# A change to a kernel

A Trainium2 kernel in raw Bass. Each change is traced through the code before it is run; then its result is given, and at the end why.

## The inputs

From the reference program:

~~~python
D_MODEL = 2048
BATCH = 1
SEQ = 256
DEPTH = 1
ATTN_HEADS = 8
ATTN_HEAD_DIM = 128
ATTN_WIDTH = ATTN_HEADS * ATTN_HEAD_DIM
DILATED_PATTERNS = ((128, 1), (512, 4), (2048, 16))
Q_BLOCK = 128
ROPE_THETA = 500000.0
ROT_DIM = ATTN_HEAD_DIM // 4
HGRN_HEADS = 8
HGRN_EXPAND = 128
HGRN_HEAD_V = 128
HGRN_KEY_WIDTH = HGRN_HEADS * HGRN_EXPAND
HGRN_VAL_WIDTH = HGRN_HEADS * HGRN_HEAD_V
HGRN_CHUNK = 64
MIX_WIDTH = ATTN_WIDTH + HGRN_VAL_WIDTH
IN_WIDTH = 3 * ATTN_WIDTH + 2 * HGRN_KEY_WIDTH + 2 * HGRN_VAL_WIDTH
D_FF = 5632
CONV_WIDTH = 3
N_MOD = 6
EPS = 1e-6
kernel_name = "hybrid_dilated_swa_hgrn2_convffn_adaln"
_drawn_inputs = setup_inputs
def setup_inputs(seed: int = 0) -> dict:
    key = jax.random.key(seed)
    ks = jax.random.split(key, 16)
    f32 = jnp.float32
    nrm = lambda k, shape, s: jax.random.normal(k, shape, f32) * s
    x = jax.random.normal(ks[0], (BATCH, SEQ, D_MODEL), f32)
    c = jax.random.normal(ks[1], (BATCH, D_MODEL), f32)
    offset = jax.random.randint(ks[2], (BATCH, 1), 0, 1024, dtype=jnp.int32)
    positions = offset + jnp.arange(SEQ, dtype=jnp.int32)[None, :]
    return {
        "x": x,
        "c": c,
        "positions": positions,
        "w_ada": nrm(ks[3], (DEPTH, D_MODEL, N_MOD * D_MODEL), 0.5 * D_MODEL ** -0.5),
        "b_ada": nrm(ks[4], (DEPTH, N_MOD * D_MODEL), 0.01),
        "norm1_w": 1.0 + nrm(ks[5], (DEPTH, D_MODEL), 0.02),
        "w_in": nrm(ks[6], (DEPTH, D_MODEL, IN_WIDTH), D_MODEL ** -0.5),
        "lb_logits": nrm(ks[7], (DEPTH + 1, HGRN_KEY_WIDTH), 0.5),
        "gnorm_w": 1.0 + nrm(ks[8], (DEPTH, HGRN_HEAD_V), 0.02),
        "w_out": nrm(ks[9], (DEPTH, MIX_WIDTH, D_MODEL), MIX_WIDTH ** -0.5),
        "norm2_w": 1.0 + nrm(ks[10], (DEPTH, D_MODEL), 0.02),
        "w_up": nrm(ks[11], (DEPTH, D_MODEL, 2 * D_FF), D_MODEL ** -0.5),
        "conv_w": nrm(ks[12], (DEPTH, CONV_WIDTH, 2 * D_FF), CONV_WIDTH ** -0.5),
        "conv_b": nrm(ks[13], (DEPTH, 2 * D_FF), 0.01),
        "w_down": nrm(ks[14], (DEPTH, D_FF, D_MODEL), D_FF ** -0.5),
        "final_norm_w": 1.0 + nrm(ks[15], (D_MODEL,), 0.02),
    }
def setup_inputs(seed=0):
    import zlib
    import numpy as np
    out = dict(_drawn_inputs(seed))
    spreads = {}
    factors = {'b_ada': 5.189,
     'norm1_w': 8.0,
     'lb_logits': 7.013,
     'gnorm_w': 8.0,
     'norm2_w': 8.0,
     'conv_b': 39.506,
     'final_norm_w': 7.547}
    for name, (base, spread) in spreads.items():
        noise = np.random.default_rng([zlib.crc32(name.encode()), seed]).standard_normal(out[name].shape)
        drawn = base * np.exp(spread * noise) if base else spread * noise
        out[name] = __import__('jax').numpy.asarray(drawn.astype(out[name].dtype))
    for name, factor in factors.items():
        out[name] = (out[name] * factor).astype(out[name].dtype)
    return out
~~~

## The kernel

This version passes the check below. Parts that the changes do not touch are left out, as marked.

~~~python
from contextlib import ExitStack
import numpy as np
import concourse.bass as bass
from concourse import mybir
F32 = mybir.dt.float32
F32R = mybir.dt.float32r
U8 = mybir.dt.uint8
I32 = mybir.dt.int32
ALU = mybir.AluOpType
ACT = mybir.ActivationFunctionType
AX = mybir.AxisListType
P = 128
SEQ, D, FF = 256, 2048, 5632
KT = D // P
TB = SEQ // P
HEADS, DH = 8, 128
# ... lines 17 to 20 left out
SCALE = DH ** -0.5
UW = 512
UK = 2
RING = 4
AHEAD = RING
AW = D // 2
# ... lines 27 to 35 left out
EARLY = 3
CHUNKS, CT = 4, 4
PER_CHUNK = 2 * EARLY
EARLY_UNITS = CHUNKS * PER_CHUNK
BANK = [(2, 0, 4)[n] if n < EARLY else n % 2 * 2 for n in range(NG)]
def unit_of(u):
    if u < EARLY_UNITS:
        return u % PER_CHUNK // 2, u // PER_CHUNK * 2 + u % 2
# ... lines 44 to 50 stand in the diff
HGRN_AT = [8 * (3 + hd) for hd in range(HEADS)]
ATT_AT = (72, 81, 90, 91, 98, 99, 106, 107)
ATT_S = (7, 7, 5, 7, 5, 7, 5, 7)
# ... lines 54 to 59 left out
def piece_steps():
    at = [EARLY_UNITS - 4 + k for k in range(4)]
# ... lines 62 to 65 left out
    for n in range(11, 14):
        at += [8 * n + k for k in (0, 1, 2, 3, 4, 5, 6)]
    return at + [OUT0 + k for k in range(25)]
# ... lines 69 to 75 stand in the diff
FINAL_DVE = ((0, slice(0, 768)), (0, slice(768, 1536)), (0, slice(1536, D)), (1, slice(1536, D)))
FINAL_ACT = ((1, slice(0, 768)), (1, slice(768, 1536)))
class Phase:
# ... lines 79 to 97 left out
class Steps:
    def __init__(self, eng, sem):
        self.eng, self.sem, self.n, self.base = eng, sem, 0, 0
    def do(self, ins):
        ins.then_inc(self.sem, 1)
        self.n += 1
    def wait(self, but=0):
        self.eng.wait_ge(self.sem, self.base + self.n - but)
    def then(self, ins):
        self.do(ins)
        self.wait()
# ... lines 109 to 113 left out
def constants():
    t, s = np.arange(P)[:, None], np.arange(P)[None, :]
    def mult(d):
# ... lines 117 to 125 left out
def build(nc, x, c, positions, w_ada, b_ada, norm1_w, w_in, lb_logits, gnorm_w, w_out,
          norm2_w, w_up, conv_w, conv_b, w_down, final_norm_w, tab_f32, tab_lv, out):
    w_in, w_out, w_up, w_down, w_ada = (w.rearrange("o k n -> (o k) n") for w in (w_in, w_out, w_up, w_down, w_ada))
    x_tok = x.rearrange("o (b p) d -> p (o b) d", p=P)
    out_tok = out.rearrange("o (b p) d -> p (o b) d", p=P)
    x1_dram = nc.dram_tensor("x1_spill", (P, TB, D), F32, kind="Internal").ap()
    with ExitStack() as ctx:
        def at(off, name, shape, dt=F32):
            return nc.alloc_sbuf_tensor_at(name, [P] + shape, dt, offset=BASE + off)
        def sem(name):
            return ctx.enter_context(nc.semaphore(name))
        BASE = 16512
        K = 1024
# ... lines 139 to 142 left out
        xT = at(16 * K, "xT", [KT, SEQ])
        h = at(64 * K, "h", [KT, 2, SEQ], F32R)
        xr = at(64 * K, "xr", [TB, D])
        g2b = at(80 * K, "g2b", [D])
        fnb = at(88 * K, "fnb", [D])
        Z = 96 * K
        pc = at(Z, "pc", [PC_RING, 2, CT * P])
# ... lines 150 to 156 stand in the diff
        proj = at(Z, "proj", [40, SEQ])
        gtok = at(Z + 16 * K, "gtok", [TB, HEADS * DH])
        vtok = at(Z + 40 * K, "vtok", [TB, 2 * HEADS * DH])
# ... lines 160 to 167 left out
        cosr = at(Z + 86 * K + 512, "cosr", [SEQ])
        sinr = at(Z + 87 * K + 512, "sinr", [SEQ])
# ... lines 170 to 193 left out
        Q = Z + 104 * K
        ident = at(Q, "ident", [P])
        ones = at(Q + 512, "ones", [P])
        evt = at(Z + 111 * K + 864 - 4 * K, "evt", [4, SEQ])
        lvl = at(Z + 111 * K + 864 - 4 * K, "lvl", [LEVELS, P])
        NPRM = 65 + 4 * 88
        prm = at(Q + K, "prm", [NPRM])
# ... lines 201 to 204 left out
        n1w, n2w, lbl = prm[:, 16:32], prm[:, 32:48], prm[:, 48:64]
        gn = prm[:, 64:65]
        cw, cb = prm[:, 65:65 + 264], prm[:, 65 + 264:65 + 352]
        csilu = small[:, 0:16]
        A1, B1, A2, B2 = (small[:, 16 + 16 * j:32 + 16 * j] for j in range(4))
        lb, one_lb, lbm = small[:, 80:88], small[:, 88:96], small[:, 96:104]
        lbe = small[:, 104:120]
        ss, rstd = small[:, 120:122], small[:, 122:124]
# ... lines 213 to 215 left out
        epsc = small[:, 130:131]
        epsq = small[:, 131:132]
        oss, ord_ = small[:, 138:154], small[:, 154:170]
        ssg = small[:, 170:178].rearrange("p (b g) -> p b g", b=TB)
        spare = small[:, 178:179]
        ssf = small[:, 179:187].rearrange("p (b g) -> p b g", b=TB)
        sparef = small[:, 187:188]
        b_shift, b_scale = small[:, 192:208], small[:, 208:224]
        gcol, acol = small[:, 224:240], small[:, 240:244]
        bank = ctx.enter_context(nc.psum_tensor("bank", [P, 8, 512], F32))
# ... lines 226 to 231 stand in the diff
        s_x = sem("s_x")
        s_xre = sem("s_xre")
        s_w = [sem(f"s_w{j}") for j in range(RING)]
# ... lines 235 to 241 stand in the diff
        s_a = [sem(f"s_a{j}") for j in range(RING)]
        s_hi = sem("s_hi")
        s_lo = sem("s_lo")
# ... lines 245 to 252 left out
        s_redc = sem("s_redc")
# ... lines 254 to 259 left out
        s_prmT = sem("s_prmT")
        s_prm = sem("s_prm")
        s_csilu = sem("s_csilu")
        s_lbd = sem("s_lbd")
        s_lbe = sem("s_lbe")
        s_lb = sem("s_lb")
        s_ms = sem("s_ms")
        s_rt = sem("s_rt")
        s_xT = sem("s_xT")
        s_xTc = sem("s_xTc")
        s_ht = sem("s_ht")
        s_hhi = sem("s_hhi")
        s_h = sem("s_h")
        s_ang = sem("s_ang")
        s_cs = sem("s_cs")
# ... lines 275 to 298 left out
        s_row = sem("s_row")
# ... lines 300 to 341 left out
        def _(sp):
            def load_first(i):
                if i >= PC_RING:
                    if i - PC_RING in PC_OF_PE:
                        sp.wait_ge(s_pcp, PC_OF_PE.index(i - PC_RING) + 1)
                    else:
                        sp.wait_ge(s_pcd, PC_OF_DVE.index(i - PC_RING) + 1)
                ch, row = i // KT * CT * P, i % KT * P
                src = w_ada[row:row + P, 0:2 * D].rearrange("p (m n) -> p m n", m=2)[:, :, ch:ch + CT * P]
                sp.dma_start(pc[:, i % PC_RING], src).then_inc(s_pc[i % PC_RING], 16)
            def load(v, src):
                if v >= RING:
                    sp.wait_ge(s_lo, v - RING + 1)
                sp.dma_start(wraw[:, v % RING], src.rearrange("(k p) n -> p k n", p=P)).then_inc(s_w[v % RING], 16)
            def load_piece(p):
                mod, half = HALVES[p // 16]
                row = p % 16 * P
                if p < RING:
                    sp.wait_ge(s_h, KT)
                sp.wait_ge(s_ada, p + 1)
                sp.dma_start(araw[:, p % RING],
                             w_ada[row:row + P, mod * D + half * AW:mod * D + (half + 1) * AW]).then_inc(s_a[p % RING], 16)
            def load_in(v):
                n, j = unit_of(v)
# ... lines 366 to 384 stand in the diff
                    load_piece(p)
                    p += 1
                if v < PROJ_UNITS:
                    load_in(v)
# ... lines 389 to 391 left out
            def load_unit(w, unit, slot, k0, col):
                sp.wait_ge(s_lo, unit + (1 - RING))
                src = w[k0:k0 + UK * P, bass.ds(col, UW)].rearrange("(k p) n -> p k n", p=P)
                sp.dma_start(wraw[:, slot], src).then_inc(s_w[slot], 16)
            def load_ada(number, slot, mod, row, half):
                sp.wait_ge(s_ada, number + 1)
                src = w_ada[bass.ds(row, P), mod * D + half * AW:mod * D + (half + 1) * AW]
                sp.dma_start(araw[:, slot], src).then_inc(s_a[slot], 16)
# ... lines 400 to 421 left out
        def _(gp):
# ... lines 423 to 460 left out
            for s in range(UP0):
# ... lines 462 to 474 left out
                if s == 115:
                    gp.wait_ge(s_ao, HEADS)
                    gp.dma_start(x1[:], x_tok).then_inc(s_xre, 16)
                if s == SUM_AT[5] + 3:
                    gp.wait_ge(s_col, 6)
                    init_acc(acc_g2[:], G2, s_accg)
            gp.wait_ge(s_h, 2 * KT)
            gp.dma_start(x1_dram, x1[:]).then_inc(s_spill, 16)
            gp.wait_ge(s_spill, 16)
            gp.wait_ge(s_pe, DOWN.pe0)
            gp.dma_start(xr[:], x1_dram).then_inc(s_xr, 16)
            gp.dma_start(fnb[:], final_norm_w.rearrange("(o d) -> o d", o=1).to_broadcast([P, D])).then_inc(s_xr, 16)
# ... lines 487 to 501 stand in the diff
                    act.wait_ge(s_pe, ready)
# ... lines 503 to 550 stand in the diff
                for q in range(2):
                    src = ps[BANK[n] + q]
                    if name in ("hi", "av"):
                        col = (name == "av") * HEADS * DH + g * UW
                        act.activation(vtok[:, q, col:col + UW], src, ACT.Copy).then_inc(s_ev, 1)
                    elif name == "hg":
                        act.activation(gtok[:, q, g * UW:(g + 1) * UW], src, ACT.Silu).then_inc(s_ev, 1)
                    else:
                        first = SLOT[name] + 4 * g + 2 * q
                        func = {"hq": ACT.Silu, "hf": ACT.Sigmoid, "aq": ACT.Copy, "ak": ACT.Copy}[name]
                        act.activation(proj[:, first:first + 2, :], src.rearrange("p (a t) -> p a t", a=2), func).then_inc(s_ev, 1)
            def x1_squares(g, b):
# ... lines 563 to 565 left out
                act.activation(x1sq[:], x1[:, b, g * UW:(g + 1) * UW], ACT.Square, accum_out=ssg[:, b, g:g + 1]).then_inc(s_x1sq, 1)
            def x1_columns(g):
                for q in range(2):
                    act.wait_ge(s_x1T, 2 * g + q + 1)
                    act.activation(x1T[:, 4 * g + 2 * q:4 * g + 2 * q + 2, :],
                                   ps[4 + 2 * (g % 2) + q].rearrange("p (a t) -> p a t", a=2), ACT.Copy).then_inc(s_x1Tc, 1)
            def gate_diagonals(q):
# ... lines 573 to 575 left out
                for e in range(4):
                    act.activation(gdiag[:, e], ident[:], ACT.Copy, scale=gcol[:, 4 * q + e:4 * q + e + 1]).then_inc(s_gdiag, 1)
            for s in range(PER_CHUNK * (CHUNKS - 1), UP0):
                v = s + AHEAD
                if s < UP0 - 1:
                    hi_part(v % RING, (v // RING + 1) * 16, s + 1)
# ... lines 582 to 587 stand in the diff
                    if s == GATE_AT[q] + 1:
                        act.wait_ge(s_gate, q + 1)
                        if q == 0:
                            act.wait_ge(s_cross, HEADS)
                        act.activation(g1b[:, q * UW:(q + 1) * UW], ps[GATE_BANK[q]], ACT.Copy).then_inc(s_g1, 1)
                        if q < 3:
                            gate_diagonals(q + 1)
                for hd in range(HEADS):
                    s0 = HGRN_AT[hd]
                    if s == s0 - 1:
# ... lines 598 to 600 left out
                        else:
                            act.wait_ge(s_lb, 1)
                        sig = proj[:, HF + hd, :]
                        act.activation(decays(0), sig.rearrange("p (n c) -> p n c", c=2), ACT.Identity,
                                       bias=lb[:, hd:hd + 1], scale=one_lb[:, hd:hd + 1]).then_inc(s_tot, 1)
                    if s == s0:
# ... lines 607 to 609 left out
                        act.activation(ks[:, 0].rearrange("p (n c) -> p n c", c=2), decays(0), ACT.Identity,
                                       bias=ones[:, 0:1], scale=-1.0).then_inc(s_ks, 1)
                    elif s == s0 + 9:
                        act.wait_ge(s_mB, hd + 1)
                        for b in range(TB):
                            for r0, w, col in ((0, 32, 0), (64, 32, 0), (0, 64, 1)):
                                src = ps[5][r0:r0 + w, (2 * col + b) * P + r0 + w:(2 * col + b) * P + r0 + 2 * w]
                                act.activation(amat[r0:r0 + w, b * P + r0 + w:b * P + r0 + 2 * w], src, ACT.Copy).then_inc(s_mC, 1)
                        act.wait_ge(s_cross, hd + 1)
                        act.activation(amat[:, 2 * P:], ps[6][:, 0:P], ACT.Copy).then_inc(s_crossC, 1)
                    elif s == s0 + 11:
                        act.wait_ge(s_o, hd + 1)
                        st.wait()
                        for b in range(TB):
                            st.do(act.activation(osq[:, b], ps[6][:, b * P:(b + 1) * P], ACT.Square,
# ... lines 625 to 631 stand in the diff
                    buf, s0 = ATT_BUF[a], ATT_AT[a]
                    before = [e for e in range(a) if ATT_BUF[e] == buf]
                    if s == s0 + 2:
# ... lines 635 to 637 left out
                        act.activation(prob[buf][:, 0:P], smask[buf][:, 0:P], ACT.Exp, bias=mx[buf][:, 0:1],
                                       scale=SCALE, accum_out=den[buf][:, 0:1]).then_inc(s_prob, 1)
                        act.activation(prob[buf][:, P:], smask[buf][:, P:], ACT.Exp, bias=mx[buf][:, 1:2],
                                       scale=SCALE, accum_out=den[buf][:, 1:2]).then_inc(s_prob, 1)
                    elif s == s0 + 4:
                        act.wait_ge(s_rden, a + 1)
                        act.activation(prob[buf][:, 0:P], prob[buf][:, 0:P], ACT.Copy, scale=rden[buf][:, 0:1]).then_inc(s_pn, 1)
                        act.activation(prob[buf][:, P:], prob[buf][:, P:], ACT.Copy, scale=rden[buf][:, 1:2]).then_inc(s_pn, 1)
                    elif s == s0 + 6:
# ... lines 647 to 649 left out
                        act.activation(probT[buf][:], ps[ATT_S[a]][:, 0:3 * P], ACT.Copy).then_inc(s_pTc, 1)
                    elif s == s0 + 8:
                        act.wait_ge(s_ao, a + 1)
                        act.activation(mhi_a[:, a, :], ps[ATT_O[a]][:, 0:SEQ], ACT.Copy).then_inc(s_amh, 1)
                for half, at_, banks in ((0, 107, (0, 1)), (1, 115, (5, 7))):
                    if s == at_:
                        for q in range(2):
                            act.wait_ge(s_yT, 2 * half + q + 1)
                            act.activation(mhi_h[:, 4 * half + 2 * q:4 * half + 2 * q + 2, :],
                                           ps[banks[q]].rearrange("p (a t) -> p a t", a=2), ACT.Identity,
                                           scale=gn).then_inc(s_hmh, 1)
                for g in range(3):
# ... lines 662 to 668 stand in the diff
            x1_squares(3, 0)
            x1_squares(3, 1)
            act.wait_ge(s_ssum, 1)
            act.activation(rstd, ss, ACT.Sqrt, bias=epsc, scale=1.0 / D).then_inc(s_rt, 1)
# ... lines 673 to 675 left out
            for k in range(KT):
                act.wait_ge(s_ht, KT + k + 1)
                act.activation(h[:, k, 0, :], htmp[:, k % 2], ACT.Identity, bias=B2[:, k:k + 1]).then_inc(s_hhi, 1)
# ... lines 679 to 714 left out
            for g in range(ph.groups):
                for j in range(AHEAD, ph.units + AHEAD):
                    if g == 0 and j == AHEAD:
                        act.wait_ge(s_convg, 11)
                        act.activation(evt[:], bank[:, 4:8, 256:512], ACT.Copy).then_inc(s_evt, 1)
# ... lines 720 to 722 left out
                    if g == 0 and j == AHEAD + 5:
                        act.wait_ge(s_prod, 11)
                        act.activation(act_hi[:, NF - 4:, :], up[:], ACT.Copy).then_inc(s_acthi, 1)
                    if g and j == AHEAD + 2:
                        final_squares(g - 1)
                    if g == 3 and j == AHEAD + 4:
                        act.activation(sparef, epsc, ACT.Sqrt).then_inc(s_sprf, 1)
            final_squares(3)
            act.wait_ge(s_xsum, 1)
            act.activation(rstd, ss, ACT.Sqrt, bias=epsc, scale=1.0 / D).then_inc(s_rt, 1)
            act.wait_ge(s_rs, 1)
            for n, (b, cols) in enumerate(FINAL_ACT):
                act.activation(xr[:, b, cols], xr[:, b, cols], ACT.Copy, scale=ss[:, b:b + 1]).then_inc(s_fina, 1)
                act.wait_ge(s_fina, n + 1)
# ... lines 737 to 760 stand in the diff
                                     csilu[:, r:r + 1], start=(r == PE_TILES[c][0] and k == 0), stop=False,
                                     skip_group_check=True)
                last.then_inc(s_pcp, 1)
            def chunk_columns(c):
                pe.wait_ge(s_pcd, sum(i < (c + 1) * KT for i in PC_OF_DVE))
                for k in range(2 * CT):
                    last = pe.matmul(ps[6 + c % 2][:, k:k + 1], acc_c[:, c % 2, k * P:(k + 1) * P], ones[:, 0:1],
# ... lines 768 to 786 stand in the diff
            def channel_unit(n, j, slot):
                for f in range(4):
                    out = ps[BANK[n] + f // 2][:, f % 2 * SEQ:(f % 2 + 1) * SEQ]
                    cols = slice(f * P, (f + 1) * P)
                    for k in range(UK):
# ... lines 792 to 795 left out
                        last = pe.matmul(out, wlo[:, slot, k, cols], h[:, kk, 0, :], start=False, stop=(kk == KT - 1),
# ... lines 797 to 908 left out
            def gate_rows(q):
                pe.wait_ge(s_gdiag, 4 * q + 4)
                if q == 0:
                    pe.wait_ge(s_mB, HEADS)
                elif q == 1:
                    pe.wait_ge(s_oc, HEADS)
                else:
                    pe.wait_ge(s_amix, q + 1)
                pe.matmul(ps[GATE_BANK[q]], ones[:], gdiag[:].rearrange("p e t -> p (e t)"), start=True, stop=True).then_inc(s_gate, 1)
            def x1_transposes(g):
                if g < 2:
                    pe.wait_ge(s_amix, HEADS)
# ... lines 921 to 924 left out
                for b in range(TB):
                    pe.wait_ge(s_x1, 2 * g + b + 1)
                    for k in range(4):
                        col = k % 2 * SEQ + b * P
                        ins = pe.transpose(ps[4 + 2 * (g % 2) + k // 2][:, col:col + P],
                                           x1[:, b, (4 * g + k) * P:(4 * g + k + 1) * P], ident[:])
                        if b and k % 2:
# ... lines 932 to 938 stand in the diff
                        scores_a(hd)
                    elif s == HGRN_AT[hd] + 7:
                        scores_b(hd)
                    elif s == HGRN_AT[hd] + 10:
                        hgrn_out(hd)
                for a in range(HEADS):
# ... lines 945 to 958 left out
                elif s == 114:
                    pe.wait_ge(s_pTc, HEADS)
                    hgrn_transposes(1, (5, 7))
            for u in range(PROJ_UNITS):
# ... lines 963 to 966 left out
                if n < EARLY:
                    pe.wait_ge(s_h, UK * (j + 1))
                if GROUPS[n][0] in ("hi", "av", "hg"):
                    token_unit(BANK[n], j, u % RING, lambda kk, tok: h[:, kk, 0, tok], lambda kk, tok: h[:, kk, 1, tok], j * UK)
                else:
# ... lines 972 to 980 stand in the diff
                return (mhi_a if kk < HEADS else mhi_h)[:, kk % HEADS, tok]
            def mix_lo(kk, tok):
                return (mlo_a if kk < HEADS else mlo_h)[:, kk % HEADS, tok]
# ... lines 984 to 1059 left out
            for g in range(ph.groups):
                if g == 2:
                    pe.wait_ge(s_redc, 5)
                down_group(ph, g, lambda k, b: act_hi[:, k, b * P:(b + 1) * P], lambda k, b: act_lo[:, k, b * P:(b + 1) * P],
                           ph.unit0 + g * ph.units, (4, 6, 0, 2)[g], 2 if g == 0 else 6,
                           lambda j: 2 * KT + (UK * j) // 4 + 1)
        @block.vector
        def _(dve):
            st = Steps(dve, s_v)
# ... lines 1069 to 1087 stand in the diff
                T1 = 6.28125
                T2 = float(np.float32(np.round((2 * np.pi - T1) * 2 ** 20) / 2 ** 20))
                T3 = 2 * np.pi - T1 - T2
                dve.wait_ge(s_in, 7 * 16)
                st.then(dve.tensor_copy(wrap, posf.bitcast(I32)))
                st.then(dve.tensor_scalar(ang, wrap, freq, None, ALU.mult))
                st.then(dve.tensor_scalar(turns, ang, 1.0 / (2 * np.pi), MAGIC, ALU.mult, ALU.add))
                st.then(dve.tensor_scalar(turns, turns, -MAGIC, None, ALU.add))
                for part in (T1, T2, T3):
                    st.then(dve.scalar_tensor_tensor(out=ang, in0=turns, scalar=-part, in1=ang, op0=ALU.mult, op1=ALU.add))
                PI = float(np.float32(3.1415925))
                st.then(dve.tensor_scalar(ang, ang, PI, -PI, ALU.min, ALU.max))
                st.then(dve.tensor_scalar(turns, ang, np.pi / 2, None, ALU.add))
                st.then(dve.tensor_scalar(wrap, turns, PI, -2 * np.pi, ALU.is_gt, ALU.mult))
                st.then(dve.tensor_tensor(turns, turns, wrap, ALU.add))
                dve.tensor_scalar(turns, turns, PI, -PI, ALU.min, ALU.max).then_inc(s_ang, 1)
            def lo_part(unit, slot, ready):
                dve.wait_ge(s_hi, unit)
                dve.wait_ge(s_pe, ready)
                dve.tensor_tensor(wlo[:, slot], wraw[:, slot], whi[:, slot].bitcast(F32), ALU.subtract).then_inc(s_lo, 1)
            def first_piece(i):
                c, r = i // KT, i % KT
                dve.wait_ge(s_pc[i % PC_RING], (i // PC_RING + 1) * 16)
                a, new = acc_c[:, c % 2], pc[:, i % PC_RING].rearrange("p m n -> p (m n)")
                if r == 0:
                    if c >= 2:
                        dve.wait_ge(s_red, c - 1)
                    ins = dve.tensor_scalar(a, new, csilu[:, r:r + 1], None, ALU.mult)
                else:
                    dve.wait_ge(s_pcd, PC_OF_DVE.index(i))
                    ins = dve.scalar_tensor_tensor(out=a, in0=new, scalar=csilu[:, r:r + 1], in1=a, op0=ALU.mult, op1=ALU.add)
                ins.then_inc(s_pcd, 1)
            def chunk(c):
                cols, sums = slice(CT * c, CT * c + CT), ps[6 + c % 2]
                dve.wait_ge(s_red, c + 1)
# ... lines 1123 to 1139 stand in the diff
            dve.wait_ge(s_csilu, 1)
# ... lines 1141 to 1172 stand in the diff
                if r == 0:
                    dve.wait_ge(s_acch[hh % 2], 16 * (hh // 2 + 1))
                dve.wait_ge(s_a[p % RING], (p // RING + 1) * 16)
                dve.wait_ge(s_ada, p + 4)
                dve.scalar_tensor_tensor(out=a, in0=araw[:, p % RING], scalar=csilu[:, r:r + 1], in1=a,
                                         op0=ALU.mult, op1=ALU.add).then_inc(s_ada, 1)
            def second_norm(hh):
# ... lines 1180 to 1185 left out
                else:
                    dve.scalar_tensor_tensor(out=A2[:, cols], in0=col2[hh], scalar=1.0, in1=n2w[:, cols],
                                             op0=ALU.add, op1=ALU.mult).then_inc(s_colr, 1)
            def level(hd, l):
# ... lines 1190 to 1194 left out
                ins = dve.tensor_tensor(both(qk[:, l + 1]), both(qk[:, l]), factors(l).unsqueeze(2).to_broadcast([P, 4 * n, w]),
# ... lines 1196 to 1262 left out
            def out_columns(g):
                dve.wait_ge(s_xre, 16)
                dve.wait_ge(s_g1, g + 1)
                for b in range(TB):
# ... lines 1267 to 1273 left out
                    dve.tensor_tensor(ytmp[:], ps[g % 2 * 2 + b], g1b[:, cols], ALU.mult).then_inc(s_evac, 1)
                    dve.wait_ge(s_evac, 2 * g + b + 1 + 4)
                    dve.tensor_tensor(x1[:, b, cols], x1[:, b, cols], ytmp[:], ALU.add).then_inc(s_x1, 1)
            dve.wait_ge(s_lvm, 1)
            dve.wait_ge(s_cst, 5)
            for s in range(PER_CHUNK * (CHUNKS - 1), UP0):
# ... lines 1280 to 1285 left out
                for hd in range(HEADS):
                    if s == HGRN_AT[hd]:
                        first_level(hd)
                    elif s in (HGRN_AT[hd] + 1, HGRN_AT[hd] + 2, HGRN_AT[hd] + 3):
                        l = 2 * (s - HGRN_AT[hd])
                        level(hd, l - 1)
                        level(hd, l)
                    elif s == HGRN_AT[hd] + 5:
                        collect(hd, 0)
# ... lines 1295 to 1301 stand in the diff
                for a in range(HEADS):
                    if s == ATT_AT[a] + 1:
                        softmax_max(a)
# ... lines 1305 to 1319 left out
                for p in range(len(PIECE_AT)):
                    if s == PIECE_AT[p]:
                        piece(p)
                for g in range(3):
                    if s == OUT_AT[g]:
                        out_columns(g)
            out_columns(3)
            dve.wait_ge(s_x1sq, 8)
            dve.tensor_reduce(ss, ssg, AX.X, ALU.add).then_inc(s_ssum, 1)
            dve.wait_ge(s_rt, 2)
            st.then(dve.reciprocal(ss, rstd))
            for b in range(TB):
                dve.tensor_scalar(diag[:, b], ident[:], ss[:, b:b + 1], None, ALU.mult).then_inc(s_diag, 1)
            dve.wait_ge(s_row, 2)
            for k in range(KT + 1):
                if k < KT:
                    if k % 2 == 0:
                        dve.wait_ge(s_x1Tc, k // 2 + 1)
                    if k >= 2:
                        dve.wait_ge(s_h, KT + k - 1)
                    dve.scalar_tensor_tensor(out=htmp[:, k % 2], in0=x1T[:, k, :], scalar=A2[:, k:k + 1], in1=ps[4][:, 0:SEQ],
                                             op0=ALU.mult, op1=ALU.mult).then_inc(s_ht, 1)
                if k >= 1:
                    dve.wait_ge(s_hhi, KT + k)
                    dve.scalar_tensor_tensor(out=h[:, k - 1, 1, :], in0=htmp[:, (k - 1) % 2], scalar=B2[:, k - 1:k],
                                             in1=h[:, k - 1, 0, :].bitcast(F32), op0=ALU.add, op1=ALU.subtract).then_inc(s_h, 1)
# ... lines 1346 to 1359 left out
            def conv_step(i, half, step):
# ... lines 1361 to 1376 left out
                elif step == 3:
                    st.wait()
                    for f in range(4):
                        ins = dve.scalar_tensor_tensor(out=dst[:, f, 2:], in0=evt[:, f, :SEQ - 2], scalar=w(0, f),
# ... lines 1381 to 1487 left out
~~~

## The check

Each version is built for the chip and then run in the instruction-level simulator with its race detector on. The run must end, and the outputs must be finite and agree with the reference within bounds. A version can fail by a data race, a semaphore race, a deadlock, NaN or inf, wrong values, a read of memory that it has not written, or a refusal by the build. The simulator fills memory that was never written with NaN and refuses most reads of bytes that still belong to an earlier tile.

## Change 1, to the kernel above

~~~diff
--- before.py
+++ after.py
@@ -44,7 +44,7 @@
     return u // 8, u % 8
 EVAC_AT = [EARLY_UNITS - PER_CHUNK + 2 * n + 1 if n < EARLY else 8 * n + 7 for n in range(NG)]
 PC_RING = 12
-PE_TILES = ((1, 4, 7, 10, 13), (3, 7, 11), (3, 7, 11), (3, 7, 11))
+PE_TILES = ((2, 5, 8, 11), (1, 5, 9, 13), (1, 5, 9, 13), (1, 5, 9, 13))
 PC_OF_PE = [c * KT + r for c in range(CHUNKS) for r in PE_TILES[c]]
 PC_OF_DVE = [i for i in range(CHUNKS * KT) if i not in PC_OF_PE]
 OUT0, UP0 = PROJ_UNITS, PROJ_UNITS + 32
@@ -69,7 +69,7 @@
 PIECE_AT = piece_steps()
 assert len(PIECE_AT) == 96
 OUT_AT = (OUT0 + 8, OUT0 + 16, OUT0 + 24)
-SUM_AT = (PIECE_AT[15] + 3, PIECE_AT[31] + 3, 95, 108, 126, 140)
+SUM_AT = (PIECE_AT[15] + 3, PIECE_AT[31] + 3, 95, 108, 127, 140)
 SUM_BANK = (7, 7, 6, 6, 4, 7)
 GATE_AT = (90, 92, 100, 102)
 GATE_BANK = (4, 6, 4, 6)
@@ -150,7 +150,6 @@
         junk = at(Z + 48 * K, "junk", [D])
         x0 = at(Z + 56 * K, "x0", [TB, D])
         rows = at(Z + 73 * K + 512, "rows", [5, P])
-        rrow = at(Z + 84 * K + 768, "rrow", [SEQ])
         diag0 = at(Z + 88 * K + 512, "diag0", [TB, P])
         acc_c = at(Z + 94 * K, "acc_c", [2, 2 * CT * P])
         htmp0 = at(Z + 102 * K, "htmp0", [2, SEQ])
@@ -226,6 +225,7 @@
         ps = [bank[:, b, :] for b in range(8)]
         col2 = [ps[SUM_BANK[hh]][:, 400 + 8 * hh:408 + 8 * hh] for hh in range(6)]
         s_in = sem("s_in")
+        s_c = sem("s_c")
         s_inc = sem("s_inc")
         s_cst = sem("s_cst")
         s_lvm = sem("s_lvm")
@@ -235,7 +235,6 @@
         s_pc = [sem(f"s_pc{j}") for j in range(PC_RING)]
         s_pcp = sem("s_pcp")
         s_pcd = sem("s_pcd")
-        s_rrow = sem("s_rrow")
         s_diag0 = sem("s_diag0")
         s_gdiag = sem("s_gdiag")
         s_gate = sem("s_gate")
@@ -366,19 +365,23 @@
                 name, g = GROUPS[n]
                 col = COLUMN[name] + g * UW
                 load(v, w_in[j * UK * P:(j + 1) * UK * P, col:col + UW])
+            sp.dma_start(rows[0:16, 0, :], c.rearrange("o (r p) -> (o r) p", p=P)).then_inc(s_c, 16)
+            sp.dma_start(ident[:], tab_f32[:, 0:P]).then_inc(s_c, 16)
+            for b in range(TB):
+                sp.dma_start(x0[:, b], x_tok[:, b]).then_inc(s_x, 16)
             for r in range(KT):
                 load_first(r)
                 if r in (11, 13):
                     load_in((r - 11) // 2)
             load_in(2)
             load_in(3)
-            for c in range(CHUNKS - 1):
+            for n in range(CHUNKS - 1):
                 for r in range(KT):
-                    load_first((c + 1) * KT + r)
+                    load_first((n + 1) * KT + r)
                     if r % 4 == 3:
-                        load_in(PER_CHUNK * c + RING + r // 4)
-                load_in(PER_CHUNK * c + RING + 4)
-                load_in(PER_CHUNK * c + RING + 5)
+                        load_in(PER_CHUNK * n + RING + r // 4)
+                load_in(PER_CHUNK * n + RING + 4)
+                load_in(PER_CHUNK * n + RING + 5)
             p = 0
             for v in range(PER_CHUNK * (CHUNKS - 1) + RING, UP0):
                 while p < len(PIECE_AT) and PIECE_AT[p] + 5 <= v:
@@ -487,15 +490,13 @@
         @block.scalar
         def _(act):
             st = Steps(act, s_s)
-            r0 = 0
-            for src in (c.rearrange("o (r p) -> (o r) p", p=P), norm1_w.rearrange("o (r p) -> (o r) p", p=P),
+            r0 = 16
+            for src in (norm1_w.rearrange("o (r p) -> (o r) p", p=P),
                         norm2_w.rearrange("o (r p) -> (o r) p", p=P), lb_logits.rearrange("o (r p) -> (o r) p", p=P),
                         gnorm_w, b_ada[:, 0:2 * D].rearrange("o (r p) -> (o r) p", p=P)):
                 n = src.shape[0]
                 act.dma_start(rows[r0:r0 + n, 0, :], src).then_inc(s_inc, 16)
                 r0 += n
-            act.dma_start(ident[:], tab_f32[:, 0:P]).then_inc(s_inc, 16)
-            act.dma_start(x0[:], x_tok).then_inc(s_x, 16)
             def hi_part(slot, count, ready=None):
                 act.wait_ge(s_w[slot], count)
                 if ready is not None:
@@ -503,48 +504,39 @@
                 act.activation(whi[:, slot], wraw[:, slot], ACT.Copy).then_inc(s_hi, 1)
             def hi_ahead(ph, unit0, i, j, pe0, loads):
                 hi_part((unit0 + j) % RING, i * loads + ((unit0 + j) // RING + 1) * 16, slot_free(ph, pe0, j))
-            act.wait_ge(s_prm, 1)
-            act.activation(csilu, prm[:, 0:16], ACT.Silu).then_inc(s_csilu, 1)
-            act.wait_ge(s_lbd, 1)
-            act.activation(lbe, lbe, ACT.Exp).then_inc(s_lbe, 1)
-            def norm_sums(src, squares):
-                for b in range(TB):
-                    if b:
-                        st.wait()
-                    st.do(act.activation(squares[:], src[:, b, :], ACT.Square, accum_out=ss[:, b:b + 1]))
-                st.wait()
-                act.activation(rstd, ss, ACT.Sqrt, bias=epsc, scale=1.0 / D).then_inc(s_rt, 1)
-            act.wait_ge(s_x, 16)
+            act.wait_ge(s_prmT, 1)
+            act.activation(csilu, ps[0][:, 0:16], ACT.Silu).then_inc(s_csilu, 1)
             act.wait_ge(s_cst, 5)
-            norm_sums(x0, junk)
+            for b in range(TB):
+                act.wait_ge(s_x, 16 * b + 16)
+                if b:
+                    st.wait()
+                st.do(act.activation(junk[:], x0[:, b, :], ACT.Square, accum_out=ss[:, b:b + 1]))
+            st.wait()
+            act.activation(rstd, ss, ACT.Sqrt, bias=epsc, scale=1.0 / D).then_inc(s_rt, 1)
             for k in range(KT // 2):
                 act.wait_ge(s_xT, k + 1)
                 act.activation(xT[:, 2 * k:2 * k + 2, :], ps[2 + k % 4][:, :].rearrange("p (a t) -> p a t", a=2),
                                ACT.Copy).then_inc(s_xTc, 1)
-            act.wait_ge(s_row, 1)
-            act.activation(rrow[:], ps[7][:, 0:SEQ], ACT.Copy).then_inc(s_rrow, 1)
             def first_hi(v):
                 hi_part(v % RING, (v // RING + 1) * 16, v - RING + 1 if v >= RING else None)
-            def chunk_hi(c):
-                for k in range(CT * c, CT * c + CT):
-                    act.wait_ge(s_ht, k + 1)
-                    act.activation(h[:, k, 0, :], htmp0[:, k % 2], ACT.Identity, bias=B1[:, k:k + 1]).then_inc(s_hhi, 1)
+            def chunk_hi(n):
+                act.wait_ge(s_redc, n + 1)
+                for k in range(CT * n, CT * n + CT):
+                    if k >= 2:
+                        act.wait_ge(s_h, k - 1)
+                    act.activation(htmp0[:, k % 2], xT[:, k, :], ACT.Identity, bias=B1[:, k:k + 1], scale=A1[:, k:k + 1]).then_inc(s_ht, 1)
+                    act.activation(h[:, k, 0, :], xT[:, k, :], ACT.Identity, bias=B1[:, k:k + 1], scale=A1[:, k:k + 1]).then_inc(s_hhi, 1)
             first_hi(0)
             first_hi(1)
             chunk_hi(0)
-            first_hi(2)
-            first_hi(3)
-            for n in range(CHUNKS - 1):
-                u0 = PER_CHUNK * n + RING
-                for j in range(4):
-                    first_hi(u0 + j)
-                chunk_hi(n + 1)
-                first_hi(u0 + 4)
-                first_hi(u0 + 5)
-                if n == 1:
-                    act.wait_ge(s_ang, 1)
-                    act.activation(sinr[:], sinr[:], ACT.Sin).then_inc(s_cs, 1)
-                    act.activation(cosr[:], cosr[:], ACT.Sin).then_inc(s_cs, 1)
+            for v in range(2, PER_CHUNK * (CHUNKS - 1) + RING):
+                first_hi(v)
+                if v % PER_CHUNK == 1:
+                    chunk_hi(v // PER_CHUNK)
+                if v == PER_CHUNK + 3:
+                    act.wait_ge(s_lbd, 1)
+                    act.activation(lbe, lbe, ACT.Exp).then_inc(s_lbe, 1)
             def evacuate(n):
                 name, g = GROUPS[n]
                 act.wait_ge(s_pe, EVAC_AT[n] + 1)
@@ -582,6 +574,10 @@
                 for n in range(NG):
                     if s == EVAC_AT[n]:
                         evacuate(n)
+                if s == EARLY_UNITS + 2:
+                    act.wait_ge(s_ang, 1)
+                    act.activation(sinr[:], sinr[:], ACT.Sin).then_inc(s_cs, 1)
+                    act.activation(cosr[:], cosr[:], ACT.Sin).then_inc(s_cs, 1)
                 if s == GATE_AT[0] - 1:
                     gate_diagonals(0)
                 for q in range(4):
@@ -625,7 +621,7 @@
                                                  accum_out=oss[:, 2 * hd + b:2 * hd + b + 1]))
                         act.wait_ge(s_scA, hd + 1)
                         act.activation(proj[:, HQ + hd, :], ps[6][:, 0:SEQ], ACT.Copy).then_inc(s_oc, 1)
-                if s == HGRN_AT[HEADS - 1] + 13:
+                if s == HGRN_AT[HEADS - 1] + 17:
                     st.wait()
                     act.activation(ord_, oss, ACT.Sqrt, bias=epsq, scale=1.0 / DH).then_inc(s_ort, 1)
                 for a in range(HEADS):
@@ -662,7 +658,7 @@
                     if s == OUT_AT[g] + 1:
                         x1_squares(g, 0)
                         x1_squares(g, 1)
-                    elif s == OUT_AT[g] + 4:
+                    elif s == OUT_AT[g] + 5:
                         x1_columns(g)
                 if s == UP0 - 3:
                     act.activation(spare, epsc, ACT.Sqrt).then_inc(s_spre, 1)
@@ -737,24 +733,15 @@
                 act.dma_start(out_tok[:, b, cols], xr[:, b, cols]).then_inc(s_out, 16)
         @block.tensor
         def _(pe):
-            pe.wait_ge(s_inc, 7 * 16)
-            pe.transpose(ps[0][:, 0:97], rows[0:97, 0, :], ident[0:97, 0:97]).then_inc(s_prmT, 1)
-            pe.wait_ge(s_x, 16)
-            for k in range(KT // 2):
-                if k >= 4:
-                    pe.wait_ge(s_xTc, k - 3)
-                for a in range(2):
-                    for b in range(TB):
-                        last = pe.transpose(ps[2 + k % 4][:, a * SEQ + b * P:a * SEQ + (b + 1) * P],
-                                            x0[:, b, (2 * k + a) * P:(2 * k + a + 1) * P], ident[:])
-                last.then_inc(s_xT, 1)
+            pe.wait_ge(s_c, 2 * 16)
+            pe.transpose(ps[0][:, 0:16], rows[0:16, 0, :], ident[0:16, 0:16]).then_inc(s_prmT, 1)
+            pe.wait_ge(s_inc, 5 * 16)
+            pe.transpose(ps[1][:, 0:97], rows[0:97, 0, :], ident[0:97, 0:97]).then_inc(s_prmT, 1)
             def first_piece(i):
                 c, r = i // KT, i % KT
                 pe.wait_ge(s_pc[i % PC_RING], (i // PC_RING + 1) * 16)
                 if r == PE_TILES[c][0]:
-                    if c == 1:
-                        pe.wait_ge(s_rrow, 1)
-                    elif c:
+                    if c >= 2:
                         pe.wait_ge(s_redc, c - 1)
                 for k in range(2 * CT):
                     last = pe.matmul(ps[6 + c % 2][:, k:k + 1], pc[:, i % PC_RING, k // CT, k % CT * P:(k % CT + 1) * P],
@@ -768,19 +755,25 @@
                                      start=False, stop=True, skip_group_check=True)
                 last.then_inc(s_red, 1)
             pe.wait_ge(s_csilu, 1)
-            for r in PE_TILES[0]:
-                first_piece(r)
-                if r == 4:
+            first_piece(2)
+            for k in range(KT // 2):
+                if k >= 4:
+                    pe.wait_ge(s_xTc, k - 3)
+                for a in range(2):
                     for b in range(TB):
-                        pe.wait_ge(s_diag0, b + 1)
-                        last = pe.matmul(ps[7][:, b * P:(b + 1) * P], ones[:], diag0[:, b], start=True, stop=True)
-                    last.then_inc(s_row, 1)
-                elif r == 7:
-                    pe.wait_ge(s_in, 7 * 16)
-                    pe.wait_ge(s_prm, 2)
-                    for t in range(4):
-                        last = pe.transpose(ps[0][:, 97 + 88 * t:97 + 88 * (t + 1)], rows[0:88, 1 + t, :], ident[0:88, 0:88])
-                    last.then_inc(s_prmT, 1)
+                        if k == 0 and a == 0:
+                            pe.wait_ge(s_diag0, b + 1)
+                        last = pe.matmul(ps[2 + k % 4][:, a * SEQ + b * P:a * SEQ + (b + 1) * P],
+                                         x0[:, b, (2 * k + a) * P:(2 * k + a + 1) * P], diag0[:, b], start=True, stop=True)
+                last.then_inc(s_xT, 1)
+            first_piece(5)
+            first_piece(8)
+            pe.wait_ge(s_in, 7 * 16)
+            pe.wait_ge(s_prm, 2)
+            for t in range(4):
+                last = pe.transpose(ps[1][:, 97 + 88 * t:97 + 88 * (t + 1)], rows[0:88, 1 + t, :], ident[0:88, 0:88])
+            last.then_inc(s_prmT, 1)
+            first_piece(11)
             chunk_columns(0)
             pe.wait_ge(s_xTc, KT // 2)
             pe.wait_ge(s_prm, 3)
@@ -932,7 +925,7 @@
                             ins.then_inc(s_x1T, 1)
             def after(s):
                 for g in range(3):
-                    if s == OUT_AT[g] + 2:
+                    if s == OUT_AT[g] + 3:
                         x1_transposes(g)
                 for hd in range(HEADS):
                     if s == HGRN_AT[hd] + 3:
@@ -972,9 +965,9 @@
                     channel_unit(n, j, u % RING)
                 if u < EARLY_UNITS - PER_CHUNK:
                     c, t = u // PER_CHUNK + 1, u % PER_CHUNK
-                    if t < 3:
+                    if t < 4:
                         first_piece(c * KT + PE_TILES[c][t])
-                    elif t == 3:
+                    if t == 3:
                         chunk_columns(c)
                 after(u)
             def mix_hi(kk, tok):
@@ -1069,19 +1062,23 @@
             dve.sem_inc(s_convu, 1)
             dve.sem_inc(s_ada, RING)
             dve.sem_inc(s_evac, 4)
-            dve.wait_ge(s_prmT, 1)
-            dve.tensor_copy(prm[:, 0:65], ps[0][:, 0:65]).then_inc(s_prm, 1)
-            st.do(dve.tensor_copy(b_shift, ps[0][:, 65:81]))
-            dve.tensor_scalar(b_scale, ps[0][:, 81:97], 1.0, None, ALU.add).then_inc(s_prm, 1)
-            dve.wait_ge(s_prm, 1)
-            st.then(dve.tensor_tensor(lbm, lbl[:, 0:8], lbl[:, 8:16], ALU.max))
-            st.do(dve.tensor_tensor(lbe[:, 0:8], lbl[:, 0:8], lbm, ALU.subtract))
-            dve.tensor_tensor(lbe[:, 8:16], lbl[:, 8:16], lbm, ALU.subtract).then_inc(s_lbd, 1)
-            dve.wait_ge(s_lbe, 1)
-            st.then(dve.tensor_tensor(lbm, lbe[:, 0:8], lbe[:, 8:16], ALU.add))
-            st.then(dve.reciprocal(lbm, lbm))
-            st.then(dve.tensor_tensor(lb, lbe[:, 0:8], lbm, ALU.mult))
-            dve.tensor_scalar(one_lb, lb, -1.0, 1.0, ALU.mult, ALU.add).then_inc(s_lb, 1)
+            def parameters():
+                dve.wait_ge(s_prmT, 2)
+                st.do(dve.tensor_copy(prm[:, 0:65], ps[1][:, 0:65]))
+                st.do(dve.tensor_copy(b_shift, ps[1][:, 65:81]))
+                dve.tensor_scalar(b_scale, ps[1][:, 81:97], 1.0, None, ALU.add).then_inc(s_prm, 2)
+                dve.wait_ge(s_prm, 2)
+                st.wait()
+            def bound_logits():
+                st.then(dve.tensor_tensor(lbm, lbl[:, 0:8], lbl[:, 8:16], ALU.max))
+                st.do(dve.tensor_tensor(lbe[:, 0:8], lbl[:, 0:8], lbm, ALU.subtract))
+                dve.tensor_tensor(lbe[:, 8:16], lbl[:, 8:16], lbm, ALU.subtract).then_inc(s_lbd, 1)
+            def bound():
+                dve.wait_ge(s_lbe, 1)
+                st.then(dve.tensor_tensor(lbm, lbe[:, 0:8], lbe[:, 8:16], ALU.add))
+                st.then(dve.reciprocal(lbm, lbm))
+                st.then(dve.tensor_tensor(lb, lbe[:, 0:8], lbm, ALU.mult))
+                dve.tensor_scalar(one_lb, lb, -1.0, 1.0, ALU.mult, ALU.add).then_inc(s_lb, 1)
             def angles():
                 posf, ang, turns, wrap = rtmp[:, 0, :], sinr[:], cosr[:], rtmp[:, 1, :]
                 MAGIC = 1.5 * 2 ** 23
@@ -1123,17 +1120,10 @@
                 st.do(dve.tensor_tensor(B1[:, cols], sums[:, 0:CT], b_shift[:, cols], ALU.add))
                 st.then(dve.tensor_tensor(acol, sums[:, CT:2 * CT], b_scale[:, cols], ALU.add))
                 dve.tensor_tensor(A1[:, cols], acol, n1w[:, cols], ALU.mult).then_inc(s_redc, 1)
-                dve.wait_ge(s_redc, c + 1)
-                for k in range(CT * c, CT * c + CT + 1):
-                    if k < CT * c + CT:
-                        if k >= 2:
-                            dve.wait_ge(s_h, k - 1)
-                        dve.scalar_tensor_tensor(out=htmp0[:, k % 2], in0=xT[:, k, :], scalar=A1[:, k:k + 1], in1=rrow[:],
-                                                 op0=ALU.mult, op1=ALU.mult).then_inc(s_ht, 1)
-                    if k > CT * c:
-                        dve.wait_ge(s_hhi, k)
-                        dve.scalar_tensor_tensor(out=h[:, k - 1, 1, :], in0=htmp0[:, (k - 1) % 2], scalar=B1[:, k - 1:k],
-                                                 in1=h[:, k - 1, 0, :].bitcast(F32), op0=ALU.add, op1=ALU.subtract).then_inc(s_h, 1)
+                for k in range(CT * c, CT * c + CT):
+                    dve.wait_ge(s_ht, k + 1)
+                    dve.wait_ge(s_hhi, k + 1)
+                    dve.tensor_tensor(h[:, k, 1, :], htmp0[:, k % 2], h[:, k, 0, :].bitcast(F32), ALU.subtract).then_inc(s_h, 1)
             def first_lo(v):
                 dve.wait_ge(s_hi, v + 1)
                 dve.tensor_tensor(wlo[:, v], wraw[:, v], whi[:, v].bitcast(F32), ALU.subtract).then_inc(s_lo, 1)
@@ -1141,32 +1131,39 @@
             for r in range(KT):
                 if r not in PE_TILES[0]:
                     first_piece(r)
-                if r == 3:
+                if r == 1:
+                    parameters()
+                elif r == 3:
                     dve.wait_ge(s_rt, 1)
                     st.then(dve.reciprocal(ss, rstd))
                     for b in range(TB):
                         dve.tensor_scalar(diag0[:, b], ident[:], ss[:, b:b + 1], None, ALU.mult).then_inc(s_diag0, 1)
-                elif r == 8:
-                    angles()
-                    dve.wait_ge(s_prmT, 2)
-                    dve.tensor_copy(prm[:, 65:], ps[0][:, 97:97 + NPRM - 65]).then_inc(s_prm, 1)
+                elif r == 13:
+                    dve.wait_ge(s_prmT, 3)
+                    dve.tensor_copy(prm[:, 65:], ps[1][:, 97:97 + NPRM - 65]).then_inc(s_prm, 1)
                 elif r in (14, 15):
                     first_lo(r - 14)
             dve.wait_ge(s_xTc, KT // 2)
-            dve.wait_ge(s_rrow, 1)
             chunk(0)
-            first_lo(2)
-            first_lo(3)
             for c in range(CHUNKS - 1):
-                v = PER_CHUNK * c + RING
+                v = PER_CHUNK * c
                 for r in range(KT):
                     if r not in PE_TILES[c + 1]:
                         first_piece((c + 1) * KT + r)
-                    if r % 4 == 3:
-                        lo_part(v + r // 4 + 1, (v + r // 4) % RING, v + r // 4 - RING + 1)
+                    if r in (2, 4, 8, 11, 15):
+                        e = (2, 4, 8, 11, 15).index(r) + 2
+                        if v + e < RING:
+                            first_lo(v + e)
+                        else:
+                            lo_part(v + e + 1, (v + e) % RING, v + e - RING + 1)
+                lo_part(v + 8, (v + 7) % RING, v + 7 - RING + 1)
+                if c == 1:
+                    bound_logits()
+                elif c == 2:
+                    bound()
                 chunk(c + 1)
-                for e in (4, 5):
-                    lo_part(v + e + 1, (v + e) % RING, v + e - RING + 1)
+            for v in range(PER_CHUNK * (CHUNKS - 1) + 2, PER_CHUNK * (CHUNKS - 1) + RING):
+                lo_part(v + 1, v % RING, v - RING + 1)
             def piece(p):
                 hh, r = p // 16, p % 16
                 a = acc[:, hh % 2 * AW:(hh % 2 + 1) * AW]
@@ -1295,7 +1292,9 @@
                 for r in range(4):
                     if s == ROPES[r] + 2:
                         turn(r)
-                if s == HGRN_AT[HEADS - 1] + 14:
+                if s == EARLY_UNITS - 3:
+                    angles()
+                if s == HGRN_AT[HEADS - 1] + 18:
                     dve.wait_ge(s_oc, HEADS)
                     dve.wait_ge(s_ort, 1)
                     st.then(dve.reciprocal(ord_, ord_))
~~~

### Trace

1. The diff, hunk by hunk.
   - `PE_TILES`: four PE pieces in every chunk, so `PC_OF_PE` has 16 entries and `PC_OF_DVE` 48.
   - `SUM_AT[4]`: 126 to 127.
   - `rrow` and `s_rrow` go; `s_c` is added.
   - SP: loads `rows[0:16]` and `ident` (on `s_c`) and `x0` in two halves (on `s_x`); the chunk loop variable is renamed.
   - ACT: starts `rows` at 16 and drops the `ident` and `x0` loads; `csilu` is read from `ps[0]`; the squares wait per half; `chunk_hi` writes `htmp0` and `h` from `xT`; one `first_hi` loop replaces the nested one, with the `lbe` Exp inside it; Sin moves to `EARLY_UNITS + 2`.
   - ACT later: the `ord_` step is 4 later, `x1_columns` 1 later.
   - PE: two transposes, into banks 0 and 1; `x0` is multiplied by `diag0` into banks 2 to 5; fourth piece per chunk; `x1_transposes` 1 later.
   - DVE: `parameters`, `bound_logits`, `bound` become functions; the loop in `chunk` only subtracts; the lo schedule changes; `angles` moves; `ord_` is 4 later.

2. Piece partition. Chunk 0 gives PE rows 2, 5, 8, 11 and later chunks 1, 5, 9, 13. Row 0 is never on PE, so DVE's initializing `if r == 0` still runs in each chunk. PE's units run `if t < 4: first_piece(c * KT + PE_TILES[c][t])`, then `chunk_columns(c)` at t = 3. That waits for 12, 24, 36, 48 on `s_pcd`, which are DVE's 12 pieces per chunk. This closes.

3. Parameters. The five remaining ACT loads fill rows 16 to 96 (16+16+16+1+32 = 81), matching `pe.wait_ge(s_inc, 5 * 16)` and the 97-row transpose; rows 0 to 15 and `ident` come under `s_c` at 32. `s_prmT` goes 1, 2, 3, waited on by ACT at 1 and DVE at 2 and 3. `s_prm` gains 2 at once and then 1, so PE's waits for 2 and 3 are met in number. The increment is `.then_inc(s_prm, 2)` on a Vector instruction. The Trainium skill's quick reference says compute semaphores increment by 1; whether the builder refuses 2 is not settled by the printed lines.

4. `s_x`. SP issues two halves back to back, each `.then_inc(s_x, 16)`, and ACT waits `16 * b + 16`. Can 16 be reached before half 0 has landed? The Trainium skill's DMA page says that two DMAs in flight on one semaphore can satisfy the first wait with the second's early increments, because the engines finish independently. Nothing in the printed lines orders the second half behind the first. So the wait for 16 is a possible race; whether the detector reports it depends on how it models increments within one queue.

5. `xT`. The matmul with lhsT `x0` block and rhs `diag0` yields x transposed times the token's reciprocal, so `scale=A1, bias=B1` produces the old value without `rrow`. PE reads `x0` after `s_diag0`, which follows `s_rt`, which follows both halves' waits. Operand shapes are 128 by 128, and each output lies within one bank. This closes apart from step 4.

6. `htmp0`. ACT writes slot k%2 after `s_h >= k - 1`, and DVE reads it after `s_ht >= k + 1` and `s_hhi >= k + 1`. For k = 2 the wait is for 1, which is DVE's read of k = 0. This closes, as does bank 7 for chunk 1, which no row matmul now touches.

7. Lo schedule, first trip (c = 0, v = 0). DVE takes units 2 and 3 with `first_lo` after r = 2 and 4, then unit 4 at r = 8 with `lo_part(5, 0, 1)`, unit 5 at r = 11, unit 6 at r = 15, unit 7 after the loop with `lo_part(8, 3, 4)`. The last needs `s_hi >= 8`. ACT has run hi 0, 1, `chunk_hi(0)`, then 2 to 7, which is 8 increments. Unit 7's load needs `s_lo >= 4`, met by unit 3. PE completes unit 3 with `s_lo` at 4. Then ACT at v = 7 enters `chunk_hi(1)` (7 % 6 = 1), and DVE's `chunk(1)` feeds it. The trip completes, without calling `bound_logits`.

8. Middle trip (c = 1, v = 6). ACT continues with `first_hi(8)` and `first_hi(9)`. The constant is `PER_CHUNK = 2 * EARLY` = 6, so `if v == PER_CHUNK + 3` holds at v = 9. There ACT executes `act.wait_ge(s_lbd, 1)` before `first_hi(10)`. At that point ACT has incremented `s_hi` 10 times, for units 0 to 9.

9. Who increments `s_lbd`? The last instruction of `bound_logits`: `dve.tensor_tensor(lbe[:, 8:16], ...).then_inc(s_lbd, 1)`. Its call is `if c == 1: bound_logits()`, placed after the r loop and after `lo_part(v + 8, ...)`. Before it, DVE in this trip must pass these:
   - r = 2, unit 8: `lo_part(9, 0, 5)`, needs `s_hi >= 9`, met.
   - r = 4, unit 9: `lo_part(10, 1, 6)`, needs 10, met.
   - r = 8, e = 4, unit 10: `lo_part(11, 2, 7)`, opens with `dve.wait_ge(s_hi, 11)`.
   - then units 11, 12, 13, with the last needing 14.

10. Can the wait for 11 be met otherwise? The printed `s_hi` increments are all in `hi_part`, on ACT, and the eleventh is `first_hi(10)`, behind the blocked wait. Could `s_lbd` be raised earlier? The DVE prologue is fully printed: `parameters()` at r = 1 raises `s_prm` and `s_v` only, and the `sem_inc` lines seed `s_convu`, `s_ada` and `s_evac`. The first trip's branch takes neither c == 1 nor c == 2. So ACT waits for DVE's `s_lbd`, and DVE waits for ACT's eleventh `s_hi`. The Trainium skill describes the Scalar and Vector queues as strict FIFO, so neither can reach past its wait. This cycle does not depend on timing.

11. Remaining places. PE stops soon after: after unit 9, `chunk_columns(2)` waits for 36 on `s_pcd`, which never comes, and SP stops in its turn. `bound()` at c == 2 is never reached. The later shifts (`SUM_AT[4]`, `OUT_AT + 3`, `OUT_AT + 5`, `HGRN_AT + 17/18`) lie past the stall; lines around `x1_transposes` and the sums are left out, so they are not judged. `angles()` at `EARLY_UNITS - 3` = 21 precedes ACT's Sin at 26, so that wait would be ordered well.

12. Weighing. The shared `s_x` is a possible semaphore race, met early if the detector treats same-queue DMAs as unordered. The increment of 2 is a lesser doubt at build. The ACT and DVE cycle over `s_lbd` and `s_hi` is certain on every schedule, with ACT at v = 9 and DVE at unit 10. The forecast is that the run never ends.

Verdict before the run: it deadlocks (chance of passing: 3 in 100).

### Result

The version failed with a semaphore race.

~~~text
SemaphoreRace: Activation (I-1537) waits for semaphore $105 s_x >= 16, which can be met by SP (I-116) (incremented it to 16) and also by SP (I-117) (incremented it to 32): on hardware the wait may pass after either.
~~~

## Trying a fix

Step 4 found it: Activation I-1537 waits for s_x >= 16, which SP I-116 or I-117 can meet. Each half needs its own semaphore. Steps 8 to 10 hold too, so the Exp moves behind `bound_logits`. The removed first `s_row` increment leaves `dve.wait_ge(s_row, 2)` one high.

~~~diff
--- before.py
+++ after.py
@@ -231,4 +231,5 @@
         s_lvm = sem("s_lvm")
         s_x = sem("s_x")
+        s_xhalf = sem("s_xhalf")
         s_xre = sem("s_xre")
         s_w = [sem(f"s_w{j}") for j in range(RING)]
@@ -369,5 +370,5 @@
             sp.dma_start(ident[:], tab_f32[:, 0:P]).then_inc(s_c, 16)
             for b in range(TB):
-                sp.dma_start(x0[:, b], x_tok[:, b]).then_inc(s_x, 16)
+                sp.dma_start(x0[:, b], x_tok[:, b]).then_inc((s_x, s_xhalf)[b], 16)
             for r in range(KT):
                 load_first(r)
@@ -509,5 +510,5 @@
             act.wait_ge(s_cst, 5)
             for b in range(TB):
-                act.wait_ge(s_x, 16 * b + 16)
+                act.wait_ge((s_x, s_xhalf)[b], 16)
                 if b:
                     st.wait()
@@ -535,5 +536,5 @@
                 if v % PER_CHUNK == 1:
                     chunk_hi(v // PER_CHUNK)
-                if v == PER_CHUNK + 3:
+                if v == 2 * PER_CHUNK + 3:
                     act.wait_ge(s_lbd, 1)
                     act.activation(lbe, lbe, ACT.Exp).then_inc(s_lbe, 1)
@@ -1330,5 +1331,5 @@
             for b in range(TB):
                 dve.tensor_scalar(diag[:, b], ident[:], ss[:, b:b + 1], None, ALU.mult).then_inc(s_diag, 1)
-            dve.wait_ge(s_row, 2)
+            dve.wait_ge(s_row, 1)
             for k in range(KT + 1):
                 if k < KT:
~~~

Each half of x0 now has one DMA and one wait for 16. With the Exp at v = 15, ACT has issued 14 hi parts before it, enough for `bound_logits`, and it still precedes `chunk_hi(3)` and `bound()`. The `s_row` count assumes that the left-out second norm likely increments once. One more semaphore and unprinted waits on `s_x` or `s_inc` are the risks, along with later schedule shifts that cannot be judged; passing is somewhat more likely than not. Chance of passing: 66 in 100.

The patched version passed the check.

The run confirms the patch as a whole, on the simulator and not on a chip; no hunk was tested alone. It cures the race and keeps the two-part load, at the price of one semaphore. The forecast's "14 hi parts before it" is wrong: 16 precede the Exp at v = 15, units 0 to 15, while `bound_logits` needs 14. The new `s_row` count rested on a guess at left-out lines, which fits the pass.

## Why change 1 failed

A count shared by two loads in flight identifies neither below the full total. The message shows it, and the Trainium skill's DMA page asks for one semaphore per in-flight slot. Before the change, one `act.dma_start(x0[:], x_tok)` made 16 the full total.

A chip could be harmed too: the `ACT.Square` of half 0 could sum bytes not yet landed, spoiling `ss`. PE's reads come behind the wait for 32.

The trace in hindsight. Step 4 found the cause, then left open whether the detector reports it. Step 12 ranked it below the cycle for being only "possible". But the check counts a semaphore race as a failure, and the `x0` wait stands in the prologue, before `first_hi(0)`. So it is met before v = 9.

The cycle of steps 8 to 10 holds in the printed code (not run). The patched version waits for `s_lbd` at `v == 2 * PER_CHUNK + 3`, which is 15. ACT reaches it only after `chunk_hi(2)` at v = 13, where `s_hi` can already be 14, so DVE can finish its c = 1 units and call `bound_logits`.

No step visited `s_row`. The change removes `last.then_inc(s_row, 1)` with the row matmuls, yet `dve.wait_ge(s_row, 2)` stayed; the patched version waits for 1. A second hang there is likely (not run).

Step 3's doubt about `.then_inc(s_prm, 2)` is answered: the patched version keeps that line and passes.

To carry over. When one DMA is split into several that share a semaphore, check every wait below the full total: unless something orders the loads, a partial count identifies none of them. A removed increment also calls for a recount of every later wait on that semaphore.
